# A change to a kernel

A Trainium2 kernel in Tile. Each change is traced through the code before it is run; then its result is given, and at the end why.

## The inputs

From the reference program:

~~~python
D_MODEL = 1024
BATCH = 1
SEQ = 256
DEPTH = 2
GRID_W = 64
CTX_LEN = 256
EPS = 1e-6
NA_HEAD_DIM = 64
NA_HEADS = D_MODEL // (2 * NA_HEAD_DIM)
NA_WIN_ROWS = 8
NA_WIN_COLS = 16
NA_W = NA_HEADS * NA_HEAD_DIM
GDN_HEAD_DIM = 128
GDN_HEADS = D_MODEL // (2 * GDN_HEAD_DIM)
GDN_W = GDN_HEADS * GDN_HEAD_DIM
GDN_CONV = 5
GDN_CHUNK = 64
EVEN_IN = 3 * NA_W + 4 * GDN_W + 4 * GDN_HEADS
EVEN_MIX = NA_W + GDN_W
MLA_V = 128
MLA_HEADS = D_MODEL // MLA_V
MLA_NOPE = 128
MLA_ROPE = 64
MLA_Q_RANK = 384
MLA_KV_RANK = 256
MLA_IN = MLA_Q_RANK + MLA_KV_RANK + MLA_ROPE
MLA_QBLOCK = 128
ROPE_THETA = 10000.0
PEER_KEYS = 128
PEER_EXPERTS = PEER_KEYS * PEER_KEYS
PEER_HEADS = 8
PEER_TOPK = 16
PEER_DKEY = 256
PEER_BLOCK = 128
N_EVEN = (DEPTH + 1) // 2
N_ODD = DEPTH // 2
CHUNK = 64
D_FF = 2816
CONV_W = D_MODEL
CONV_K = 3
CONV_GROUPS = 16
POOL_W = D_MODEL
POOL_WINDOWS = (2, 4, 8, 16)
POOL_GROUPS = len(POOL_WINDOWS)
POOL_GC = POOL_W // POOL_GROUPS
N_BRANCH = 2
def setup_inputs(seed=0):
    out = dict(first_inputs(seed))
    for name, value in second_inputs(seed + 1).items():
        if name != "x":
            out[name + "_2"] = value
    return out
def setup_inputs(seed=0):
    import zlib
    import numpy as np
    out = dict(_drawn_inputs(seed))
    spreads = {}
    factors = {'norm1_g': 4.111,
     'gdn_norm_g': 5.408,
     'na_rpb': 8.0,
     'mla_q_g': 8.0,
     'mla_kv_g': 8.0,
     'b_gate_2': 8.0,
     'b_pool_group_2': 6.739}
    for name, (base, spread) in spreads.items():
        noise = np.random.default_rng([zlib.crc32(name.encode()), seed]).standard_normal(out[name].shape)
        drawn = base * np.exp(spread * noise) if base else spread * noise
        out[name] = jnp.asarray(drawn.astype(out[name].dtype))
    for name, factor in factors.items():
        out[name] = (out[name] * factor).astype(out[name].dtype)
    return out
~~~

## The kernel

This version passes the check below. Parts that the changes do not touch are left out, as marked.

~~~python
import math
from contextlib import ExitStack, contextmanager
import numpy as np
import concourse.bass as bass
import concourse.tile as tile
from concourse import mybir
from concourse._compat import with_exitstack
F32 = mybir.dt.float32
F32R = mybir.dt.float32r
F16 = mybir.dt.float16
BF16 = mybir.dt.bfloat16
I32 = mybir.dt.int32
# ... lines 13 to 16 left out
P = 128
# ... lines 18 to 195 left out
def tile_blocks(ctx: ExitStack, tc: tile.TileContext, A, out, stop=None, dbg=None):
# ... lines 197 to 199 left out
    pps = ctx.enter_context(tc.tile_pool(name="ps", bufs=4, space=bass.MemoryType.PSUM))
    pdr = ctx.enter_context(tc.tile_pool(name="dr", bufs=1, space=bass.MemoryType.DRAM))
    scopes = [(base, {"H": 2, "T2": 4, "S": 24}, {"raw": (None, 0), "hl": (None, 0, 0)})]
    @contextmanager
    def phase(name, raw=0, hl=0, hw=1024, side="left", **tags):
        halt = False
        def pool(n):
            return tc.tile_pool(name=n, bufs=1, reuse_waits="tile", side=side)
        with pool(name + "w") as w, pool(name) as p:
            e = (p, tags, {"raw": (w, raw), "hl": (w, hl, hw)})
            scopes.append(e)
            try:
                yield
            except _Stop:
                halt = True
            scopes.remove(e)
        if halt:
            raise _Stop
    def stream(kind, skip=0):
        return [s[2][kind] for s in reversed(scopes) if s[2][kind][1]][skip]
    def T(tag, shape, dt=F32):
        uid[0] += 1
        for p, tags, _ in reversed(scopes):
            if tag in tags:
                return p.tile(shape, dt, tag=tag, name=f"t{uid[0]}", bufs=tags[tag])
        raise KeyError(tag)
    def const(shape, dt=F32, at=-1):
        uid[0] += 1
        return scopes[at][0].tile(shape, dt, tag=f"c{uid[0]}", name=f"c{uid[0]}", bufs=1)
    def PS(tag="b"):
        uid[0] += 1
        return pps.tile([P, 512], F32, tag=tag, name=f"p{uid[0]}")
# ... lines 232 to 237 left out
    def mm(o, l, r, first=True, last=True):
        nc.tensor.matmul(o, l, r, start=first, stop=last)
# ... lines 240 to 243 left out
    def tt(o, a, b, op, e=None):
        (e or nc.vector).tensor_tensor(o, a, b, op)
# ... lines 246 to 250 left out
    def stt(o, a, s, b, op0, op1):
        nc.vector.scalar_tensor_tensor(o, a, s, b, op0=op0, op1=op1)
    def f(ap):
        return ap.bitcast(F32)
    def load(src, n=2048, skip=0):
        uid[0] += 1
        w, raw = stream("raw", skip)
        t = w.tile([P, 2048], F32, tag="raw", name=f"w{uid[0]}", bufs=raw)
        nc.sync.dma_start(t[:, :n], src)
        return t
    def hl_part(raw, s, m, e=None):
        w, hl, hw = stream("hl")
        uid[0] += 1
        hi = w.tile([P, hw], F32R, tag="whi", name=f"wh{uid[0]}", bufs=hl)
        lo = w.tile([P, hw], F32R, tag="wlo", name=f"wl{uid[0]}", bufs=hl)
        i = nc.scalar.copy(hi[:, :m], raw[:, s : s + m])
        if pin[0]:
            tc.keep_in_program_order(i)
        tt(lo[:, :m], raw[:, s : s + m], f(hi[:, :m]), ALU.subtract, e)
        return hi, lo
    pin = [False]
    def feed(srcs, look):
        def parts():
            for src, n, e in srcs:
                raw = src() if callable(src) else load(src, n)
                hw = stream("hl")[2]
                for s in range(0, n, hw):
                    yield hl_part(raw, s, min(hw, n - s), e)
        it = parts()
        q = []
        def get():
            while len(q) <= look:
                p = next(it, None)
                if p is None:
                    break
                q.append(p)
            hi, lo = q.pop(0)
            return lambda s, w: (hi[:, s : s + w], lo[:, s : s + w])
        return get
    class Slab:
        def __init__(self, src, n=2048, gran=1024, e=None):
            raw = load(src, n)
            self.gran = gran
            self.parts = [hl_part(raw, s, min(gran, n - s), e) for s in range(0, n, gran)]
        def __call__(self, s, w):
            k, r = divmod(s, self.gran)
# ... lines 297 to 308 left out
    def split(dst, src):
        nc.scalar.copy(dst[0], src)
        tt(dst[1], src, f(dst[0]), ALU.subtract)
    def newton(v, n, scale, out_scale=1.0, v2=None):
# ... lines 313 to 315 left out
        else:
            stt(m, v, EPS, v2, ALU.add, ALU.add)
# ... lines 318 to 322 left out
        stt(t, t, -0.5 * c, y, ALU.mult, ALU.mult)
        stt(y, t, 1.5 * c, y, ALU.add, ALU.mult)
        tt(t, m, y, ALU.mult)
        tt(t, t, y, ALU.mult)
        stt(t, t, -10.0 / 3.0 * c**2, t, ALU.add, ALU.mult)
        stt(y, t, 5.0 * c**4, y, ALU.add, ALU.mult)
        return y
    def rstd_of(srcs, dim, scr):
        n = len(srcs)
        ss = T("S", [P, n])
        for k, s in enumerate(srcs):
            nc.scalar.activation(scr(k), s, AF.Square, accum_out=ss[:, k : k + 1])
        return newton(ss, n, 1.0 / dim)
    cst = const([P, C_N])
# ... lines 337 to 340 left out
    condT = const([P, 8, 2])
    nc.sync.dma_start(condT, A["cond"])
    n1 = const([P, 2, 8])
    n2 = const([P, 2, 8])
    nc.sync.dma_start(n1, A["n1"])
    nc.sync.dma_start(n2, A["n2"])
    sel2 = const([5, 2])
    nc.gpsimd.memset(sel2, 1.0)
    tt(sel2[:4, :], ident[:4, 0:2], ident[:4, 2:4], ALU.add)
    cact = const([P, 8, 2])
# ... lines 351 to 389 stand in the diff
            W = load(A["ada_w"][l, 2 * n + kh], 2048, kh)
# ... lines 391 to 413 stand in the diff
        return t
    def norm_T(srcs, dst, dim, xtag, groups=None, gain=None, at=0):
        n = len(srcs)
        xa = T(xtag, [P, n, dim])
        rs = rstd_of(srcs, dim, lambda k: xa[:, k, :])
        for k, s in enumerate(srcs):
            ts(xa[:, k, :], s, rs[:, k : k + 1], ALU.mult)
        w = n * P
        for j in range(dim // P):
            ps = PS("ab"[j % 2])
            for k in range(n):
                tp(ps[:, k * P : (k + 1) * P], xa[:, k, j * P : (j + 1) * P])
            h, o = dst[:, j, at * P : at * P + w]
            if gain is not None:
                g = gain[:, j : j + 1]
                nc.scalar.activation(h, ps[:, :w], AF.Copy, scale=g)
                stt(o, ps[:, :w], g, f(h), ALU.mult, ALU.subtract)
            else:
                tmp = T("T2", [P, 512])
                for c0, c1, s, b in groups(j):
                    nc.scalar.activation(tmp[:, c0:c1], ps[:, c0:c1], AF.Identity, bias=b, scale=s)
                nc.vector.tensor_copy(h, tmp[:, :w])
                tt(o, tmp[:, :w], f(h), ALU.subtract)
    def mod_tile(R, t, l, which, c, dst, xtag):
        ss = T("S", [P, 2])
        xa = T(xtag, [P, 1024])
        for n in range(2):
            ns = slice(n * 512, (n + 1) * 512)
            nc.scalar.activation(xa[:, ns], R[:, t, ns], AF.Square, scale=1.0 / 32, accum_out=ss[:, n : n + 1])
        rs = newton(ss[:, 0:1], 1, 1.0, 1.0, ss[:, 1:2])
        for n in range(2):
            ns = slice(n * 512, (n + 1) * 512)
            ts(xa[:, ns], R[:, t, ns], rs, ALU.mult)
# ... lines 447 to 449 left out
            tmp = T("T2", [P, 512])
            for j in range(4):
                sc = adaS[l][:, 2 * which + 1, 4 * n + j, c : c + 1]
                sh = adaS[l][:, 2 * which, 4 * n + j, c : c + 1]
# ... lines 454 to 456 left out
            tt(o, h4(tmp), f(h), ALU.subtract)
    def mod_groups(l, which, conds=(0, 1)):
        def g(j):
            sc, sh = adaS[l][:, 2 * which + 1, j, :], adaS[l][:, 2 * which, j, :]
            return [(256 * k, 256 * k + 256, sc[:, c : c + 1], sh[:, c : c + 1]) for k, c in enumerate(conds)]
        return g
    def proj_tok(wsrc, lhs, tiles, sink, nb=2, after=None, head=()):
        srcs = [lambda r=r: r for r in head] + [wsrc[i] for i in range(len(head), 2 * nb)]
        get = feed([(s, 2048, None) for s in srcs], 0)
        for n in range(nb):
            ws = [get() for _ in range(4)]
# ... lines 468 to 474 left out
    def stat_tile(ps, W, off, rhs, nk=8):
        for k in range(nk):
            mm3(ps, W(off + k * P, P), rhs[k] if isinstance(rhs, list) else rhs[:, k, :], k == 0, k == nk - 1)
    def softmax_rows(s, nk, mx, scale, tag="T2"):
# ... lines 479 to 482 left out
        nc.scalar.activation(p[:, :nk], s, AF.Exp, bias=nm, scale=scale, accum_out=sm)
        ri = T("S", [P, 1])
        nc.vector.reciprocal(ri, sm)
        ts(p[:, :nk], p[:, :nk], ri, ALU.mult)
        return p
    def h4(ap):
        return ap.rearrange("p (h d) -> p h d", d=P)
    def bc4(ap):
# ... lines 491 to 497 stand in the diff
        nc.sync.dma_start(cw, A["conv"])
        ones = const([P, P], F32, 1)
        nc.gpsimd.memset(ones, 1.0)
        rq = const([P, 16], F32, 1)
        gt = const([P, 4, 2, 2, 4], F32, 1)
        S3 = [P, 4, 2, 4]
        xg, e, z, z2, pl, g, be, t0, ngc, egc, kdc, bnd = (const(S3, F32, 1) for _ in range(12))
        al = const([P, 8], F32, 1)
        identb = const([P, P], BF16, 1)
        nc.gpsimd.tensor_copy(identb, ident)
        mneg = [const([P, 4, P], BF16, 1) for _ in range(2)]
        for d in range(2):
            tri = cst[:, None, C_TRI + d * P : C_TRI + (d + 1) * P].to_broadcast([P, 4, P])
# ... lines 511 to 513 left out
        def gates_head():
            for d in range(2):
                a = gdv[:, None, 8 + 4 * d : 12 + 4 * d].to_broadcast([P, 4, 4])
# ... lines 517 to 521 left out
        def gates():
# ... lines 523 to 540 left out
            stt(F(pl), F(pl), 2.0, F(z), ALU.mult, ALU.mult)
            ts(al, al, -1.0, ALU.mult)
            yield
            stt(F(g), F(xg), 0.0, F(pl), ALU.max, ALU.add)
            yield
            for d in range(2):
                tt(g[:, :, d, :], g[:, :, d, :], al[:, None, 4 * d : 4 * d + 4].to_broadcast([P, 4, 4]), ALU.mult)
            yield
        kt = T("T8", [P, 4, 512])
        qs = T("T8", [P, 4, 512])
# ... lines 551 to 553 left out
        with W1():
# ... lines 555 to 558 left out
            get = feed(srcs, 2)
            ps = PS()
            stat_tile(ps, get(), 0, hT)
            gr = T("T2", [16, 512])
            nc.scalar.copy(gr, ps[:16, :])
# ... lines 564 to 576 left out
            def conv_post(j, o):
                if j < 8:
                    sq = T("T2", [P, 512])
                    nc.scalar.activation(sq, o, AF.Square)
                    for t in range(4):
                        mm(ss[:, j * 4 + t : j * 4 + t + 1], sq[:, HS(t)], ones[:, 0:1])
                else:
# ... lines 584 to 586 left out
                    nc.scalar.copy(vk[:, :, HS(j - 8)], h4(pt))
            for j in range(12):
                W = get()
# ... lines 590 to 592 left out
                xp = T("G2", [P, 2, 260])
                nc.gpsimd.memset(xp[:, :, 0:2], 0.0)
                nc.gpsimd.memset(xp[:, :, 258:260], 0.0)
                nc.scalar.copy(xp[:, :, 2:258], ps.rearrange("p (s t) -> p s t", s=2))
                if j == 8:
                    kn = T("T8", [P, 4, 512])
                    vk = T("T8", [P, 4, 512])
# ... lines 600 to 608 left out
                ac = T("G2", [P, 2, 256])
                ts(ac, xp[:, :, 0:256], cw[:, j, 0:1], ALU.mult)
                for k in range(1, 5):
                    stt(ac, xp[:, :, k : k + 256], cw[:, j, k : k + 1], ac, ALU.mult, ALU.add)
                o = (qs, kt)[j // 4][:, j % 4, :] if j < 8 else T("G2", [P, 512])
                nc.scalar.activation(o, ac.rearrange("p s t -> p (s t)"), AF.Silu)
                post.append(lambda j=j, o=o: conv_post(j, o))
                if j > 0:
                    for _ in range(3):
                        next(gstep, None)
            knT = T("T8", [P, 4, 512])
            for j in range(8):
                W = get()
                ps = PS("ab"[j % 2])
# ... lines 623 to 668 left out
        def na_thread():
# ... lines 670 to 677 left out
            for hp in range(4):
# ... lines 679 to 684 left out
                for part in (1, 0):
                    nk = 2 if part == 0 else 4
# ... lines 687 to 732 left out
        def prep(t):
            U = T("H" if t < 2 else "U" if t == 2 else "T16", [P, 2, 4, 512])
# ... lines 735 to 752 left out
        def inv_thread(t):
# ... lines 754 to 758 left out
            U = [units[t, d] for d in D2]
# ... lines 760 to 778 left out
            for b in range(1, 7):
# ... lines 780 to 788 left out
                for d in D2:
# ... lines 790 to 792 left out
                    tt(U[d][2], U[d][2], pp, ALU.subtract)
# ... lines 794 to 800 left out
        def chain_pre(us):
            wk = {}
            for t, d in us:
                kg = T("G2", [P, 512])
                tt(h4(kg), h4(kn[:, t, :]), bc4(egc[:, t, d, :]), ALU.mult, nc.gpsimd)
                pw = PS("a")
                for h in range(4):
                    mm(pw[:, HS(h)], kg[:, HS(h)], units[t, d][2][:, HS(h)])
                wk[t, d] = T("G2", [P, 512])
                nc.scalar.activation(wk[t, d], pw, AF.Copy, scale=-1.0)
            return wk
        def chain(us, wk, last=False):
            first = wk is None
            us_, kes = {}, {}
            for t, d in us:
                PP = units[t, d][2]
                pu = PS("a")
                for h in range(4):
                    mm(pu[:, HS(h)], PP[:, HS(h)], vk[:, t, HS(h)], True, first)
                    if not first:
                        mm(pu[:, HS(h)], wk[t, d][:, HS(h)], state[d][:, HS(h)], False, True)
                u = us_[t, d] = T("G2", [P, 512])
                tt(h4(u), h4(pu), bc4(be[:, t, d, :]), ALU.mult)
            sn = {}
            for t, d in us:
                if last:
                    break
                ke = kes[t, d] = T("G2", [P, 512])
# ... lines 829 to 832 left out
            if not first:
                for t, d in us:
                    pq = PS("a")
                    for h in range(4):
                        mm(pq[:, HS(h)], qs[:, h, HS(t)], state[d][:, HS(h)])
# ... lines 838 to 840 left out
                    else:
                        qd = T("G2", [P, 512])
# ... lines 843 to 845 left out
            for t, d in us:
# ... lines 847 to 849 left out
                for h in range(4):
                    mm(pe[:, HS(h)], kes[t, d][:, HS(h)], us_[t, d][:, HS(h)])
# ... lines 852 to 856 left out
            for t, d in us:
                po = PS("a")
                for h in range(4):
                    mm(po[:, HS(h)], units[t, d][3][:, HS(h)], us_[t, d][:, HS(h)])
                if t not in oacc:
                    oacc[t] = units[t, d][0]
                    nc.scalar.copy(oacc[t], po)
                else:
                    tt(oacc[t], oacc[t], po, ALU.add)
            yield
        yT = []
        def gdn_out(ts_):
            n = len(ts_)
            m = T("S", [P, 4 * n])
            for k, t in enumerate(ts_):
                scr = T("G2", [P, 512])
# ... lines 873 to 883 left out
            for k, t in enumerate(ts_):
                gzt = T("G2", [P, 512])
                nc.sync.dma_start(gzt, gz[:, t, :])
                yb = T("G2", [P, 512])
# ... lines 888 to 891 left out
            if not yT:
                yT.append(Pair("H", [P, 8, 512]))
            for k, t in enumerate(ts_):
# ... lines 895 to 897 left out
                split(yT[0][:, 4:8, HS(t)], h4(pt))
            yield
        def chain_thread():
            while not ready >= {0, 1}:
                yield
            yield from chain([(0, 0), (1, 1)], None)
            wk = chain_pre([(1, 0), (0, 1)])
            yield
            yield from chain([(1, 0), (0, 1)], wk)
            yield from gdn_out([0, 1])
            while not na_done[0]:
                yield
            for hp in range(4):
                split(yT[0][:, hp, :], yN[:, hp, :])
                yield
            while not ready >= {2, 3}:
                yield
            wk = chain_pre([(2, 0), (3, 1)])
            wk.update(chain_pre([(3, 0), (2, 1)]))
            yield
            yield from chain([(2, 0), (3, 1)], wk)
            yield from chain([(3, 0), (2, 1)], wk, True)
            yield from gdn_out([2, 3])
# ... lines 921 to 933 stand in the diff
                    if th in live and next(th, "end") == "end":
                        live = [x for x in live if x is not th]
                        if th is ad:
                            head = [load(A["w_o0"][q]) for q in range(2)]
        if dbg is not None and "yT" in dbg:
            with phase("tapy", T16=1):
                y = T("T16", [P, 8, 512])
                for k in range(8):
                    tt(y[:, k, :], f(yT[0].hi[:, k, :]), f(yT[0].lo[:, k, :]), ALU.add)
                tap("yT", y)
        done("gdn")
        return yT[0], head
    def residual(R, g_of, wsrc, yT, tiles, after=None, head=()):
        def sink(n, t, ps):
            ns = slice(n * 512, (n + 1) * 512)
            y = T("T2", [P, 512])
            tt(y, ps, g_of(t)[:, ns], ALU.mult)
            tt(R(t)[:, ns], R(t)[:, ns], y, ALU.add)
        proj_tok(wsrc, yT, tiles, sink, 2, after, head)
    i16 = cst[:, C_I16 : C_I16 + 16]
    def peer(l, hT, nt, gd, ud, npre):
# ... lines 955 to 961 stand in the diff
        iota = const([P, P, 8], F16)
        nc.gpsimd.iota(iota, [[1, P], [0, 8]], base=0, channel_multiplier=0, allow_small_or_imprecise_dtypes=True)
        i1T, i2T, ghT, glH = (const([P, Tn], F16) for _ in range(4))
        glT = const([P, Tn])
        v16 = T("T4", [P, nt, 8, 2, 16])
        x16 = T("T4", [P, nt, 8, 2, 16], U32)
        sk = T("T8", [P, 2048])
        nc.sync.dma_start(sk, A["psk"][l])
        def scores(j, qy):
            ps = PS("a")
            for t in range(nt):
                mm(ps[:, HS(t)], qy[:, HS(t)], sk[:, HS(j)])
            S = T("T2", [P, 512])
            nc.scalar.copy(S[:, :Tn], ps[:, :Tn])
            for t in range(nt):
# ... lines 977 to 984 left out
        def put(j, src):
            nonlocal prev
            qy = T("T2", [P, 512])
            nc.scalar.copy(qy[:, :Tn], src)
# ... lines 989 to 991 left out
        if nt == 4:
            Ws = [Slab(A["pq"][l, s]) for s in range(2)]
            pss = [PS() for _ in range(4)]
# ... lines 995 to 1001 left out
        else:
            for j, ps in enumerate(pairs_by_token([A["pq"][l, 0], A["pq"][l, 1]], hT)):
# ... lines 1004 to 1011 left out
        def router(t):
            xf = T("T1", [P, 2, 16, 8], F16)
            nc.gpsimd.tensor_copy(xf.rearrange("p q a h -> p h q a"), x16[:, t])
            cd = T("T2", [P, 8, 64])
            s1, s2 = v16[:, t, :, 0, :], v16[:, t, :, 1, :]
            tt(cd[:, :, 0:16], s1[:, :, 0:1].to_broadcast([P, 8, 16]), s2, ALU.add)
            for a0, a1, w, o in ((1, 4, 8, 16), (4, 8, 4, 40), (8, 16, 1, 56)):
                na = a1 - a0
                tt(
                    cd[:, :, o : o + na * w].rearrange("p h (a b) -> p h a b", b=w),
                    s1[:, :, a0:a1, None].to_broadcast([P, 8, na, w]),
                    s2[:, :, None, 0:w].to_broadcast([P, 8, na, w]),
# ... lines 1024 to 1027 left out
            cd2 = T("T2", [P, 8, 64])
# ... lines 1029 to 1038 left out
            tt(ga, cv, cv[:, :, 0:1].to_broadcast([P, 8, 16]), ALU.subtract)
# ... lines 1040 to 1044 left out
            tt(gk, gk, sm[:, None, :].to_broadcast([P, 16, 8]), ALU.mult)
            W8 = T("T2", [P, 4, P])
# ... lines 1047 to 1051 left out
            tt(bv, c, m, ALU.subtract)
            stt(av, c, 32.0, av, ALU.is_ge, ALU.add)
            stt(av, c, 40.0, av, ALU.is_ge, ALU.add)
            tt(m, av, m, ALU.add)
            stt(bv, av, -8.0, bv, ALU.mult, ALU.add)
            ts(av, c, 44.0, ALU.is_ge)
            for th in (48.0, 52.0, 56.0):
                stt(av, c, th, av, ALU.is_ge, ALU.add)
            tt(m, av, m, ALU.add)
            stt(bv, av, -4.0, bv, ALU.mult, ALU.add)
            ts(av, c, 16.0, ALU.is_ge)
            tt(sel[:, 0, :], av, m, ALU.add)
            stt(sel[:, 1, :], av, -16.0, bv, ALU.mult, ALU.add)
            for k in range(2):
                yield
                oh = T("T4", [P, 16, P], F16)
                tt(oh, sel[:, k, None, :].to_broadcast([P, 16, P]), iota16, ALU.is_equal)
                o4 = oh.rearrange("p a (k h) -> p a k h", h=8)
                tt(o4, o4, xf[:, k, :, None, :].to_broadcast([P, 16, 16, 8]), ALU.mult)
# ... lines 1071 to 1078 left out
            nc.scalar.copy(i1T[:, HS(t)], pt[:, HS(0)])
            nc.scalar.copy(i2T[:, HS(t)], pt[:, HS(1)])
            nc.scalar.activation(ghT[:, HS(t)], pt[:, HS(2)], AF.Copy, scale=GSC)
            stt(glT[:, HS(t)], pt[:, HS(2)], GSC, ghT[:, HS(t)], ALU.mult, ALU.subtract)
            nc.gpsimd.tensor_copy(glH[:, HS(t)], glT[:, HS(t)])
        iota16 = const([P, 16, P], F16)
        nc.gpsimd.tensor_copy(
            iota16.rearrange("p a (b c) -> p a b c", c=8), iota[:, 0:16, None, :].to_broadcast([P, 16, 16, 8])
        )
        st = [None]
        def gbuild(gb):
            tb, g2 = divmod(gb, 4)
# ... lines 1091 to 1093 left out
            oh = T("T8", [P, 4, P, 8], F16)
            def bt(k):
                return k[:, None, t0 : t0 + 8].to_broadcast([P, P, 8])
# ... lines 1097 to 1104 left out
            for q in range(2):
                ps = PS("ab"[q])
                for r in range(4):
                    k = 4 * q + r
                    mm(ps[:, HS(r)], oh[:, 1, :, k], oh[:, 2, :, k], True, False)
                    mm(ps[:, HS(r)], oh[:, 1, :, k], oh[:, 3, :, k], False, True)
# ... lines 1111 to 1114 left out
            if g2 == 3:
                nc.sync.dma_start(gd[tb], st[0].rearrange("p a b -> p (a b)"))
        def ahead():
            part = None
            for c, k in pre.items():
                for e in range(4):
                    if e % 2 == 0:
                        raw = load(A["pu"][l, 2 * c + e // 2])
# ... lines 1123 to 1128 left out
        def u_ahead():
            it = next(gen, None)
# ... lines 1131 to 1137 left out
            nc.sync.dma_start(ud[k, :, e * Tn : (e + 1) * Tn], a)
        late = 16 // nt
        rate = (4 * npre - late) / (16 * nt + 6) * 1.0001
# ... lines 1141 to 1146 left out
        for _ in router(0):
            fill(1.0)
        for t in range(nt):
            nxt = router(t + 1) if t + 1 < nt else iter(())
            for k in range(16):
                fill(1.0)
                gbuild(16 * t + k)
                if k % 2:
                    next(nxt, None)
            for _ in nxt:
# ... lines 1157 to 1163 stand in the diff
        acc = None
        HG = {}
        pv4 = {}
        def u_part(c, s):
            if s == 0:
                HG[c] = T(big, [P, 4, 2, Tn], F32R)
                HG[c, "g"] = T("T8" if nt == 4 else "T4", [P, ntb, P])
                nc.sync.dma_start(HG[c, "g"], gd[:, :, HS(c)].rearrange("b p e -> p b e"))
            if c not in pre:
                W = Slab(A["pu"][l, 2 * c + s])
            elif s == 0:
                HG[c, "a"] = load(ud[pre[c]], 4 * Tn)
            for e in range(2):
                k = 2 * s + e
                if c in pre:
                    a = HG[c, "a"][:, k * Tn : (k + 1) * Tn]
                else:
                    ps = PS()
                    stat_tile(ps[:, :Tn], W, e * 1024, hT)
                    a = T("T2", [P, 512])[:, :Tn]
                    nc.scalar.activation(a, ps[:, :Tn], AF.Gelu)
                av = a.rearrange("p (b t) -> p b t", t=32)
                tt(av, av, HG[c, "g"][:, :, k * 32 : (k + 1) * 32], ALU.mult)
                split((HG[c][:, k, 0, :], HG[c][:, k, 1, :]), a)
        def v_part(c, hf, acc):
            v_tiles(c, hf, acc, Slab(A["pv"][l, 2 * c + hf]), range(nt))
        def v_tiles(c, hf, acc, W, tiles):
            for t in tiles:
                if nt == 4:
                    ps = PS("a")
                elif c == 0:
                    ps = pv4[t, hf] = PS("a")
                else:
                    ps = pv4[t, hf]
                for k in range(4):
                    mm3(
# ... lines 1200 to 1202 left out
                        k == 0 and (nt == 4 or c == 0),
                        k == 3 and (nt == 4 or c == 31),
                    )
                if nt == 4:
                    o = acc[:, t, hf * 512 : (hf + 1) * 512]
                    if c == 0:
                        nc.vector.tensor_copy(o, ps)
# ... lines 1210 to 1225 stand in the diff
                v_tiles(31, hf, acc, Ws[hf], [t])
        if nt == 4:
            return lambda t, n: acc[:, t, n * 512 : (n + 1) * 512]
        return lambda t, n: pv4[t, n]
    def peer_add(R, g_of, y, tiles):
        for t in tiles:
            for n in range(2):
                ns = slice(n * 512, (n + 1) * 512)
                w = T("T2", [P, 512])
                tt(w, y(t, n), g_of(t)[:, ns], ALU.mult)
                tt(R(t)[:, ns], R(t)[:, ns], w, ALU.add)
    def front():
        levb = const([P, 14, P], BF16)
        with phase("W3", 2):
            return front_body(levb)
    def front_body(levb):
        pin[0] = True
        W1 = phase("W1", 0, 4)
        W1.__enter__()
        with phase("A0", 2, T16=2):
            R = T("T16", [P, 4, 1024])
            for n in range(2):
                ada_direct(0, n)
# ... lines 1249 to 1255 stand in the diff
            nc.sync.dma_start(lf, A["cst"][:, C_LEV:].rearrange("p (n c) -> p n c", c=P))
            nc.gpsimd.tensor_copy(levb, lf)
            tap("h0", f(hT.hi))
            done("h0")
        @contextmanager
        def inner():
# ... lines 1262 to 1268 stand in the diff
            gb = []
            def after():
                nc.sync.dma_start(R, A["x"])
                gb.extend(gate_b(0, 2, c) for c in range(2))
            residual(lambda t: R[:, t, :], lambda t: gb[t // 2], A["w_o0"], yT, range(4), after, head)
            tap("xm0", R)
            done("xm0")
            nc.sync.dma_start(rd, R)
            pin[0] = False
            h2 = Pair("H", [P, 8, 512])
# ... lines 1279 to 1291 stand in the diff
            nc.sync.dma_start(R, rd)
            gb = [gate_b(0, 5, c, "T4") for c in range(2)]
            for t in range(4):
                peer_add(lambda t: R[:, t, :], lambda t: gb[t // 2], y, [t])
                mod_tile(R, t, 1, 0, t // 2, hT, "T4")
            tap("xl0", R)
            done("xl0")
            for tiles, src, kt, w, c0 in ((range(4), A["mwa"], 3, 320, 384), ((2, 3), A["mwb"], 2, 384, 0)):
                n = 8 * w
                ws = []
                for s in range(0, n, kt * w):
                    m = min(kt * w, n - s)
                    ws.append(hl_part(load(src[:, s : s + m], m), 0, m))
                for i, t in enumerate(tiles):
                    ps = PS("ab"[i % 2])
                    for k in range(8):
                        hi, lo = ws[k // kt]
                        o = k % kt * w
                        mm3(ps[:, :w], hT[:, k, HS(t)], (hi[:, o : o + w], lo[:, o : o + w]), k == 0, k == 7)
                    nc.scalar.copy(pm[:, t, c0 : c0 + w], ps[:, :w])
# ... lines 1312 to 1321 stand in the diff
        nc.sync.dma_start(qg, A["mqg"])
        nc.sync.dma_start(kg, A["mkg"])
        cq = Pair("Q4", [P, 3, 256])
        ckv = Pair("K4", [P, 2, 512])
        norm_T([pm[:, t, 384:640] for t in range(4)], ckv, 256, "T4", None, kg)
        norm_T([pm[:, t, :384] for t in (2, 3)], cq, 384, "T4", None, qg)
        def do_rope(dst, src, t, nh):
            c = rope[:, t, None, 0:64].to_broadcast([P, nh, 64])
            tt(dst, src, c, ALU.mult)
            tmp = T("T2", [P, 512])[:, : nh * 64].rearrange("p (h c) -> p h c", c=64)
            for q in range(2):
                for r in range(2):
                    a = slice(q * 32 + r * 16, q * 32 + r * 16 + 16)
                    b = slice(q * 32 + (1 - r) * 16, q * 32 + (1 - r) * 16 + 16)
                    tt(
                        tmp[:, :, a],
                        src[:, :, b],
                        rope[:, t, None, 64 + a.start : 64 + a.stop].to_broadcast([P, nh, 16]),
# ... lines 1340 to 1344 left out
        W = Slab(A["muk"])
        for c in range(8):
            ps = PS("ab"[c % 2])
            for k in range(2):
                mm3(ps, W(c * 256 + k * P, P), ckv[:, k, :], k == 0, k == 1)
            nc.scalar.copy(kn[:, c, :], ps)
        krT = const([P, 512])
        pt = PS()
        for t in range(4):
            kr = T("T2", [P, 2, 64])
            src = pm[:, t, None, 640:704]
# ... lines 1356 to 1361 left out
        nc.scalar.copy(krT, pt)
        W = Slab(A["muqr"], 1536, 512)
        qrT = const([P, 4, 256])
        raws = []
        for t in range(2):
# ... lines 1367 to 1369 left out
            raw = T("T2", [P, 8, 64])
            nc.scalar.copy(raw, ps.rearrange("p (h c) -> p h c", c=64))
            raws.append(raw)
        qn = T("T8", [P, 8, 256])
        for s in range(2):
            W = Slab(A["muq"][s], 1536, 768)
            for c in range(4):
                ps = PS("ab"[c % 2])
                for k in range(3):
                    mm3(ps[:, :256], W(c * 384 + k * P, P), cq[:, k, :], k == 0, k == 2)
                nc.scalar.copy(qn[:, 4 * s + c, :], ps[:, :256])
        for t in range(2):
            qr = T("T2", [P, 8, 64])
            do_rope(qr, raws[t], t, 8)
# ... lines 1384 to 1386 left out
            nc.scalar.copy(qrT[:, :, HS(t)], h4(pt))
        W = Slab(A["muv"])
        for n in range(2):
            for t in range(4):
                ps = PS("ab"[t % 2])
                for k in range(2):
                    mm3(ps, ckv[:, k, HS(t)], W(n * 1024 + k * 512, 512), k == 0, k == 1)
# ... lines 1394 to 1400 stand in the diff
            for qt in range(2):
                ps = PS()
                mm(ps, qn[:, h, HS(qt)], kn[:, h, :], True, False)
                mm(ps, qrT[r, h // 2, HS(qt)], krT[r, :], False, True)
                mx = T("S", [P, 1])
                nc.vector.tensor_reduce(mx, ps, AX.X, ALU.max)
                p.append(softmax_rows(ps, 512, mx, scale, "P2"))
            return p
        def attend(h, p):
            PT = T("T4", [P, 4, 256])
            for qt in range(2):
# ... lines 1412 to 1414 left out
                nc.scalar.copy(PT[:, :, HS(qt)], h4(pt))
            py = PS("a")
            for k in range(4):
                mm(py[:, :256], vt[:, k, HS(h)], PT[:, k, :], k == 0, k == 3)
            split(yT[:, h, :], py[:, :256])
        with phase("C2", P2=4):
# ... lines 1421 to 1436 stand in the diff
        def sink(n, t, ps):
            ns = slice(n * 512, (n + 1) * 512)
            y = T("T2", [P, 512])
            tt(y, ps, g[:, ns], ALU.mult)
            tt(X[:, t, ns], X[:, t, ns], y, ALU.add)
            if n == 1:
                mod_tile(X, t, 1, 1, 1, h2, "T4")
        proj_tok(A["mwo"], yT, range(2), sink)
        tap("xm1", X)
        done("xm1")
        return X, h2
    def peer1(X, h2):
        gd = pdr.tile([8, P, 4096], F32, tag="gd1", name="gd1")
        ud = pdr.tile([12, P, 1024], F32, tag="ud1", name="ud1")
        dense = peer(1, h2, 2, gd, ud, 12)
        with phase("D2", T8=4, T4=4):
            y = dense()
            ctx.enter_context(phase("E", side="right", T8=2, T4=3))
            g = gate_b(1, 5, 1)
            pre = const([P, 6, 8])
            nc.sync.dma_start(pre, A["pre"])
            return first_edge(X, y, g, pre), pre
    def first_edge(X, y, g, pre):
        pg = post(6)
        hT = Pair("T8", [P, 8, 256])
        for t in range(2):
            ss = T("S", [P, 2])
            for n in range(2):
                ns = slice(n * 512, (n + 1) * 512)
                w = T("T2", [P, 512])
                tt(w, y(t, n), g[:, ns], ALU.mult)
                tt(X[:, t, ns], X[:, t, ns], w, ALU.add)
                sq = T("T2", [P, 512])
# ... lines 1470 to 1473 left out
            stt(X[:, t, :], X[:, t, :], rs, pg, ALU.mult, ALU.mult)
            if dbg is not None and "xf" in dbg:
                nc.sync.dma_start(dbg["xf"][:, t, :], X[:, t, :])
            pre_tile(X, t, 0, pre, hT)
# ... lines 1478 to 1480 left out
    def post(k):
        t = T("T4", [P, 1024])
        nc.sync.dma_start(t, A["post"][k : k + 1, :].to_broadcast([P, 1024]))
        return t
    def pre_tile(X, t, k, pre, hT, ss=None):
        if ss is None:
            ss = T("S", [P, 2])
            for n in range(2):
                sq = T("T2", [P, 512])
# ... lines 1490 to 1493 left out
        xa = T("T4", [P, 1024])
        for n in range(2):
# ... lines 1496 to 1500 left out
            for j in range(4):
                g = pre[:, k, 4 * n + j : 4 * n + j + 1]
                h, o = hT[:, 4 * n + j, HS(t)]
                nc.scalar.activation(h, ps[:, HS(j)], AF.Copy, scale=g)
                stt(o, ps[:, HS(j)], g, f(h), ALU.mult, ALU.subtract)
    def edge(X, y, k, half, pre):
        pg = post(k)
        hT = Pair("T8", [P, 8, 256]) if k < 5 else None
        for t in range(2):
            ss, s2 = T("S", [P, 2]), T("S", [P, 2])
            for n in range(2):
                sq = T("T2", [P, 512])
                nc.scalar.activation(sq, y(t, n), AF.Square, scale=1.0 / 32, accum_out=ss[:, n : n + 1])
            rs = newton(ss[:, 0:1], 1, 1.0, 0.5 if half else 1.0, ss[:, 1:2])
            for n in range(2):
                ns = slice(n * 512, (n + 1) * 512)
                w = T("T2", [P, 512])
                stt(w, y(t, n), rs, pg[:, ns], ALU.mult, ALU.mult)
                tt(X[:, t, ns], X[:, t, ns], w, ALU.add)
                if hT is not None:
                    sq = T("T2", [P, 512])
# ... lines 1522 to 1524 left out
            if hT is not None:
                pre_tile(X, t, k + 1, pre, hT, s2)
# ... lines 1527 to 1531 left out
        ps = PS()
# ... lines 1533 to 1535 left out
    def pairs_by_token(srcs, hT):
        Ws = [Slab(src, e=nc.gpsimd) for src in srcs]
        z = {}
        for t in range(2):
            for q, W in enumerate(Ws):
                ps = token_tile(W, hT, t)
                z[q, t] = T("T2", [P, 256])
                nc.scalar.copy(z[q, t], ps[:, :256])
# ... lines 1544 to 1549 left out
    def ffn(X, l, k, pre, hT):
        w = 2 * l + k
        acc = {(t, n): None for t in range(2) for n in range(2)}
        def gated(pg, pu, n):
            a = T("T2", [P, 256])[:, :n]
# ... lines 1555 to 1557 left out
        def up(s):
# ... lines 1559 to 1562 left out
            ap = T("A2", [P, 2, 256], F32R)
            split((ap[:, 0, :], ap[:, 1, :]), gated(pg[:, :256], pu[:, :256], 256))
            return ap
        def up_tokens(slabs):
            Ws = [Slab(A["fgu"][w, s], e=nc.gpsimd) for s in slabs]
            at = {}
# ... lines 1569 to 1594 left out
        with phase(f"F{w}", A2=6):
# ... lines 1596 to 1605 left out
            return edge(X, lambda t, n: acc[t, n], 3 * l + 2 * k, True, pre)
    def hybrid(X, l, pre, hv, gaT, hT):
        with phase(f"Y{l}", C8=4, P2=4, X2=2):
            return hybrid_body(X, l, pre, hv, gaT, hT)
    def hybrid_body(X, l, pre, hv, gaT, hT):
        cnt = const([P, 4, 256])
# ... lines 1612 to 1616 left out
        def cv_post(i, pc, pv):
            cs = T("T2", [P, 256])
            nc.scalar.copy(cs, pc)
# ... lines 1620 to 1622 left out
            ac = T("T2", [P, 256])
            ts(ac, u[:, 0:256], hvc(16, i), ALU.mult)
            stt(ac, u[:, 1:257], hvc(24, i), ac, ALU.mult, ALU.add)
            stt(ac, u[:, 2:258], hvc(32, i), ac, ALU.mult, ALU.add)
            return ac
        def bp_post(i, ac, pb, pp):
# ... lines 1629 to 1633 left out
            nc.scalar.copy(prev[:, 16:], pp)
# ... lines 1635 to 1640 left out
            dd = T("T2", [P, 256])
            tt(dd, prev[:, 16:], cnt[:, g, :], ALU.mult)
            tt(dd, dd, p0[:, 16:], ALU.subtract)
# ... lines 1644 to 1651 left out
        ac = cv_post(0, next(pcs), next(pcs))
        bp_post(0, ac, next(pcs), next(pcs))
# ... lines 1654 to 1666 left out
        pT = Pair("T8", [P, 8, 256])
        W = Slab(A["hpg"][l])
        for g in range(4):
            for co in range(2):
                ps = PS("ab"[co])
# ... lines 1672 to 1680 left out
                tmp = T("T2", [P, 256])
# ... lines 1682 to 1684 left out
        for s in range(4):
            Wc = Slab(A["hco"][l, s])
            pcs = []
            for c in range(2):
                ps = PS("ab"[c])
                stat_tile(ps[:, :256], Wc, c * 1024, cT)
                ya = T("T2", [P, 256])
# ... lines 1692 to 1694 left out
            for c in range(2):
                ps = PS("ab"[c])
                stat_tile(ps[:, :256], Wp, c * 1024, pT)
                yp = T("T2", [P, 256])
# ... lines 1699 to 1705 left out
        return edge(X, lambda t, n: res[t, n], 3 * l + 1, False, pre)
    def second(X, y=None):
        hv = const([P, 2, 56])
        nc.sync.dma_start(hv, A["hv"])
        if y is None:
            pre = const([P, 6, 8])
            nc.sync.dma_start(pre, A["pre"])
            hT = Pair("T8", [P, 8, 256])
            for t in range(2):
                pre_tile(X, t, 0, pre, hT)
        else:
            hT, pre = y
        gaT = T("H", [P, 2, 8, 256])
        for l in range(2):
            hT = ffn(X, l, 0, pre, hT)
            tap(f"f1_{l}", X)
            hT = hybrid(X, l, pre, hv, gaT, hT)
            tap(f"mx_{l}", X)
            hT = ffn(X, l, 1, pre, hT)
            tap(f"f2_{l}", X)
    rd = pdr.tile([P, 4, 1024], F32, tag="rd", name="rd")
    try:
        if stop == "second":
            X = T("H", [P, 2, 1024])
            nc.sync.dma_start(X, A["xf_in"])
            ctx.enter_context(phase("G", 3, 5, side="right"))
            ctx.enter_context(phase("E", side="right", T8=2, T4=3))
# ... lines 1733 to 1741 stand in the diff
    except _Stop:
        pass
def kernel(**inputs):
    import concourse.bacc as _bacc
    import concourse.tile as _tile
    from concourse.bass_utils import run_bass_kernel_spmd as _run
    arrays = _layout({k: np.asarray(v) for k, v in inputs.items()})
    nc = _bacc.Bacc("TRN2", target_bir_lowering=False, num_devices=1)
    A = {
# ... lines 1751 to 1759 left out
~~~

## The check

Each version is built for the chip and then run in the instruction-level simulator with its race detector on. The run must end, and the outputs must be finite and agree with the reference within bounds. A version can fail by a data race, a semaphore race, a deadlock, NaN or inf, wrong values, a read of memory that it has not written, or a refusal by the build. The simulator fills memory that was never written with NaN and refuses most reads of bytes that still belong to an earlier tile. Tile gives a tile its slot at its first write; tiles of one tag take their slots in the order in which the code first writes them, while other ready work may be reordered; a deadlock over slots is found when the kernel is built.

## Change 1, to the kernel above

~~~diff
--- before.py
+++ after.py
@@ -351,39 +351,48 @@
     nc.scalar.activation(cact, condT, AF.Silu)
     ada_d = [pdr.tile([2, 6144], F32, tag=f"ada{l}", name=f"ada{l}") for l in range(2)]
     adaS = [const([P, 4, 8, 2]) for _ in range(2)]
-    def ada_cond(at):
-        c = const([P, 156], F32R, at)
-        nc.gpsimd.memset(f(c), 0.0)
-        c4 = c[:, :32].rearrange("p (k c) -> p k c", c=4)
-        nc.scalar.copy(c4[:, :, 0:2], cact)
-        tt(c4[:, :, 2:4], cact, f(c4[:, :, 0:2]), ALU.subtract)
-        return c
-    def ada_out(l, n, ps, split_cond, tag):
-        row = T(tag, [5, 512])
-        if split_cond:
-            nc.scalar.copy(row[:4], ps[:4])
+    ones1 = const([P, 3])
+    nc.gpsimd.memset(ones1, 1.0)
+    nc.gpsimd.memset(ones1[:, 1:2], 0.0)
+    def ada_put(l, n, po, c0):
+        v, hf = divmod(n, 2)
+        s = {0: 0, 1: 1, 3: 2, 4: 3}[v]
+        o = adaS[l][:, s, hf * 4 : hf * 4 + 4, c0:]
+        i = po[:, :8].rearrange("p (a b) -> p a b", b=2)[:, :, c0:]
+        if s in (1, 3):
+            g = (n1, n2)[s // 2][:, l, hf * 4 : hf * 4 + 4, None].to_broadcast([P, 4, 2 - c0])
+            stt(o, i, 1.0, g, ALU.add, ALU.mult)
         else:
-            nc.gpsimd.memset(row, 0.0)
-            nc.scalar.copy(row[:2], ps[:2])
-        nc.sync.dma_start(row[4:5, :], A["ada_b"][l : l + 1, n * 512 : (n + 1) * 512])
-        v, hf = divmod(n, 2)
-        po = PS()
-        if v in (2, 5):
-            mm(po[:2, :], sel2, row)
-            ro = T(tag, [2, 512])
-            nc.scalar.copy(ro, po[:2, :])
-            nc.sync.dma_start(ada_d[l][:, n * 512 : (n + 1) * 512], ro)
-        else:
-            for q in range(4):
-                mm(po[:, 2 * q : 2 * q + 2], row[:, q * P : (q + 1) * P], sel2)
-            s = {0: 0, 1: 1, 3: 2, 4: 3}[v]
-            o = adaS[l][:, s, hf * 4 : hf * 4 + 4, :]
-            i = po[:, :8].rearrange("p (a b) -> p a b", b=2)
-            if s in (1, 3):
-                g = (n1, n2)[s // 2][:, l, hf * 4 : hf * 4 + 4, None].to_broadcast([P, 4, 2])
-                stt(o, i, 1.0, g, ALU.add, ALU.mult)
+            nc.vector.tensor_copy(o, i)
+    def ada_thread(blocks, acc_tag, row_tag, raws):
+        for l, n, c0 in blocks:
+            acc = T(acc_tag, [P, 2, 512])
+            nc.gpsimd.memset(acc[:, c0:, :], 0.0)
+            for c in range(c0, 2):
+                nc.sync.dma_start(acc[0:1, c, :], A["ada_b"][l : l + 1, n * 512 : (n + 1) * 512])
+            for k, w in enumerate(raws(l, n)):
+                for c in range(c0, 2):
+                    stt(acc[:, c, :], w, cact[:, k, c : c + 1], acc[:, c, :], ALU.mult, ALU.add)
+                if k % 2:
+                    yield
+            v = n // 2
+            po = PS()
+            if v in (2, 5):
+                m = 2 - c0
+                if c0:
+                    mm(po[:1, :], ones1[:, 0:1], acc[:, 1, :])
+                else:
+                    mm(po[:2, :], ones1[:, 0:2], acc[:, 0, :], True, False)
+                    mm(po[:2, :], ones1[:, 1:3], acc[:, 1, :], False, True)
+                ro = T(row_tag, [2, 512])
+                nc.scalar.copy(ro[:m], po[:m, :])
+                nc.sync.dma_start(ada_d[l][c0:, n * 512 : (n + 1) * 512], ro[:m])
             else:
-                nc.vector.tensor_copy(o, i)
+                for q in range(4):
+                    for c in range(c0, 2):
+                        mm(po[:, 2 * q + c : 2 * q + c + 1], acc[:, c, HS(q)], ones1[:, 0:1])
+                ada_put(l, n, po, c0)
+            yield
     def ada_direct(l, n):
         ps = PS()
         for kh in range(2):
@@ -391,23 +400,14 @@
             for k in range(4):
                 k8 = kh * 4 + k
                 mm(ps[:2], cact[:, k8, :], W[:, k * 512 : (k + 1) * 512], k8 == 0, k8 == 7)
-        ada_out(l, n, ps, False, "T2")
-    def ada_thread(blocks, condR, tag):
-        get = feed([(A["ada_w"][l, 2 * n + q], 2048, None) for l, n in blocks for q in range(2)], 1)
-        nk = stream("hl")[2] // 512
-        for l, n in blocks:
-            ps = PS()
-            for q in range(8 // nk):
-                W = get()
-                for k in range(nk):
-                    k8 = nk * q + k
-                    c = condR[:, 4 * k8 : 4 * k8 + P]
-                    h, o = W(k * 512, 512)
-                    mm(ps, c, h, k8 == 0, False)
-                    mm(ps, c, o, False, k8 == 7)
-                if q == 8 // nk - 1:
-                    ada_out(l, n, ps, True, tag)
-                yield
+        row = T("T2", [5, 512])
+        nc.gpsimd.memset(row, 0.0)
+        nc.scalar.copy(row[:2], ps[:2])
+        nc.sync.dma_start(row[4:5, :], A["ada_b"][l : l + 1, n * 512 : (n + 1) * 512])
+        po = PS()
+        for q in range(4):
+            mm(po[:, 2 * q : 2 * q + 2], row[:, q * P : (q + 1) * P], sel2)
+        ada_put(l, n, po, 0)
     def gate_b(l, v, c, tag="T4"):
         t = T(tag, [P, 1024])
         nc.sync.dma_start(t, ada_d[l][c : c + 1, v * 1024 : (v + 1) * 1024].to_broadcast([P, 1024]))
@@ -491,7 +491,7 @@
         return ap[:, :, None].to_broadcast([P, 4, P])
     def HS(h):
         return slice(h * P, (h + 1) * P)
-    def even_mixer(hT, condR, levb, W1):
+    def even_mixer(hT, levb, W1):
         gdv = const([P, 144], F32, 1)
         nc.sync.dma_start(gdv, A["gdv"].to_broadcast([P, 144]))
         cw = const([P, 12, 5], F32, 1)
@@ -921,13 +921,18 @@
         def then(*gens):
             for gn in gens:
                 yield from gn
-        with phase("A2", 0, 3, 512, T8=1, U=1, T4=3, S0=2, S1=2, G2=10):
+        with phase("A2", AD=2, T8=1, U=1, T4=3, S0=2, S1=2, G2=10):
             yN = T("T8", [P, 4, 512])
             for t in (egc, kdc, bnd):
                 nc.scalar.activation(F(t), F(t), AF.Exp)
-            ab = [(0, n) for n in range(4, 12)] + [(1, n) for n in range(4)]
+            def raws(l, n):
+                for kh in range(2):
+                    w = load(A["ada_w"][l, 2 * n + kh])
+                    for k in range(4):
+                        yield w[:, k * 512 : (k + 1) * 512]
+            ab = [(0, n, 0) for n in range(4, 10)]
             i0, i1 = then(inv_thread(0), inv_thread(2)), then(inv_thread(1), inv_thread(3))
-            na, ad, ch = na_thread(), ada_thread(ab, condR, "G2"), chain_thread()
+            na, ad, ch = na_thread(), ada_thread(ab, "AD", "G2", raws), chain_thread()
             live = [i0, na, ad, na, ad, ch, i1, na, ad, na]
             while live:
                 for th in list(live):
@@ -955,7 +960,7 @@
         pre = {(2 * k + 1) * 32 // (2 * npre): k for k in range(npre)}
         with phase(f"R{l}", T16=2 if nt == 4 else 1, T8=2 if nt == 4 else 3, T4=3, T1=6, TG=1, M=4, UA=2):
             peer_route(l, hT, nt, gd, ud, pre)
-        return lambda: peer_dense(l, hT, nt, gd, ud, pre)
+        return lambda side=(): peer_dense(l, hT, nt, gd, ud, pre, iter(side))
     def peer_route(l, hT, nt, gd, ud, pre):
         Tn = nt * P
         npre = len(pre)
@@ -1157,7 +1162,7 @@
                 pass
         for _ in range(late + 1):
             u_ahead()
-    def peer_dense(l, hT, nt, gd, ud, pre):
+    def peer_dense(l, hT, nt, gd, ud, pre, side):
         Tn = nt * P
         big = "T16" if nt == 4 else "T8"
         ntb = Tn // 32
@@ -1210,16 +1215,17 @@
                     else:
                         tt(o, o, ps, ALU.add)
         for c in range(32):
-            if c < 32:
-                u_part(c, 0)
+            u_part(c, 0)
             if c == 1 and nt == 4:
                 acc = T("T16", [P, 4, 1024])
-            if 0 < c < 32:
+            if c > 0:
                 v_part(c - 1, 0, acc)
-            if c < 32:
-                u_part(c, 1)
-            if 0 < c < 32:
+                next(side, None)
+            next(side, None)
+            u_part(c, 1)
+            if c > 0:
                 v_part(c - 1, 1, acc)
+                next(side, None)
         Ws = [Slab(A["pv"][l, 62 + hf]) for hf in range(2)]
         for t in range(nt):
             for hf in range(2):
@@ -1249,7 +1255,6 @@
             nc.sync.dma_start(R, A["x"])
             for n in range(2, 4):
                 ada_direct(0, n)
-            condR = ada_cond(0)
             hT = Pair("H", [P, 8, 512])
             norm_T([R[:, k, :] for k in range(4)], hT, D, "T16", mod_groups(0, 0))
             lf = T("T16", [P, 14, P])
@@ -1262,7 +1267,7 @@
             with phase("A1", G2=8):
                 yield
             W1.__exit__(None, None, None)
-        yT, head = even_mixer(hT, condR, levb, inner)
+        yT, head = even_mixer(hT, levb, inner)
         ctx.enter_context(phase("G", 3, 5, side="right"))
         with phase("A3", T4=2):
             R = T("T16", [P, 4, 1024])
@@ -1279,13 +1284,20 @@
             for t in range(4):
                 mod_tile(R, t, 0, 1, t // 2, h2, "T8")
             tap("h2_0", f(h2.hi))
-            return h2, condR
+            return h2
     def peer0(h2):
         gd = pdr.tile([16, P, 4096], F32, tag="gd", name="gd0")
         ud = pdr.tile([12, P, 2048], F32, tag="ud", name="ud0")
         dense = peer(0, h2, 4, gd, ud, 12)
         with phase("B2", T16=4, T8=2, T4=4):
-            y = dense()
+            def raws(l, n):
+                for q in range(4):
+                    w = T("T4", [P, 1024])
+                    nc.sync.dma_start(w, A["ada_w"][l, 2 * n + q // 2, :, q % 2 * 1024 : (q % 2 + 1) * 1024])
+                    for k in range(2):
+                        yield w[:, k * 512 : (k + 1) * 512]
+            ab = [(0, 10, 0), (0, 11, 0)] + [(1, n, n > 3) for n in range(12)]
+            y = dense(ada_thread(ab, "T4", "T2", raws))
             hT = Pair("T16", [P, 8, 512])
             R = T("H", [P, 4, 1024])
             pm = T("H", [P, 4, 704])
@@ -1312,10 +1324,10 @@
             tap("pm", pm)
             done("pm")
         return R, pm
-    def mla(R, pm, condR):
+    def mla(R, pm):
         with phase("C", T16=2, T8=3, T4=3, Q4=2, K4=2):
-            return mla_body(R, pm, condR)
-    def mla_body(R, pm, condR):
+            return mla_body(R, pm)
+    def mla_body(R, pm):
         rope = const([P, 2, P])
         nc.sync.dma_start(rope, A["rope"].rearrange("p (t c) -> p t c", t=2))
         qg, kg = const([P, 3]), const([P, 2])
@@ -1394,7 +1406,6 @@
                 nc.vector.tensor_copy(vt[:, t, n * 512 : (n + 1) * 512], ps)
         yT = Pair("T8", [P, 8, 256])
         scale = 192.0**-0.5
-        ad = ada_thread([(1, n) for n in range(4, 12)], condR, "T2")
         def scores(h):
             r = slice(64 * (h % 2), 64 * (h % 2) + 64)
             p = []
@@ -1421,16 +1432,10 @@
             prev = None
             for h in range(8):
                 p = scores(h)
-                for _ in range(2):
-                    next(ad, None)
                 if prev is not None:
                     attend(h - 1, prev)
-                for _ in range(2):
-                    next(ad, None)
                 prev = p
             attend(7, prev)
-            for _ in ad:
-                pass
         X = R[:, 2:4, :]
         g = gate_b(1, 2, 1)
         h2 = Pair("H", [P, 8, 256], True)
@@ -1733,9 +1738,9 @@
             second(X)
         else:
             with phase("A", T16=1, T8=5):
-                h2, condR = front()
+                h2 = front()
             R, pm = peer0(h2)
-            X, h2 = mla(R, pm, condR)
+            X, h2 = mla(R, pm)
             y = peer1(X, h2)
             done("xf")
             second(X, y)
~~~

### Trace

1. Inventory in diff order.
 - `ada_cond`, `ada_out` go; new const `ones1` [P,3], `ada_put`, and a new `ada_thread` with an `acc` tile [P,2,512], `po` in PSUM tag "b", and writes to `adaS` and `ada_d`.
 - `ada_direct` gets the row path inline, `row` [5,512] in T2.
 - `even_mixer` loses `condR`.
 - Phase A2 drops raw/hl arguments (0,3,512), gains AD=2; local `raws` uses `load`; blocks are (0,4..9).
 - `peer` and `peer_dense` gain `side`; the c loop gains `next(side, None)`.
 - `front_body`, `mla` and `mla_body` lose `condR`; `peer0` passes a 14-block thread using T4 and T2; the mla thread goes.

2. Does `ones1` hold the right pattern? Memset 1.0, then column 1 to 0.0, gives [1,0,1]. `ones1[:, 0:2]` is [1,0] and sends the column sums of `acc[:, 0, :]` to row 0. `ones1[:, 1:3]` is [0,1] and adds those of `acc[:, 1, :]` to row 1. The first matmul has start True, the second False, on the same 2 partitions and the same 512 columns, so every bit is set and the second accumulates (the Trainium skill, PSUM page). One output is 512 fp32, exactly one bank. For c0=1, `ones1[:, 0:1]` gives one row at `po[:1]`, copied to `ro[:1]` and DMAed to `ada_d[l][1:, ...]`, also one row.

3. Is the accumulation the same mathematics? `stt(acc[:, c, :], w, cact[:, k, c : c + 1], acc[:, c, :], ALU.mult, ALU.add)` forms w·cact per partition, and the later matmul with ones sums partitions. `ada_direct` contracts `cact[:, k8, :]` with `W[:, k*512...]`, k8 = 4kh+k. In A2, `enumerate` gives k = 4kh + k as `raws` yields. In peer0, q=3 reads `2n+1`, columns 1024:2048, giving k 6 and 7: the same blocks. Bias: `acc[:, c0:, :]` is zeroed, then the DMA replaces partition 0 only, so the sum over partitions holds the bias once. Memset, DMA and stt overlap on a tile, so the tracked dependencies order them. Operands are fp32 in SBUF, starting at partition 0, and the output equals the input elementwise.

4. Column path. `mm(po[:, 2*q + c : ...+1], acc[:, c, HS(q)], ones1[:, 0:1])` has lhsT [128,128], rhs [128,1], output [128,1]. Does each start=True spoil the earlier columns? It clears bits, not data (the Trainium skill, PSUM page), and no column is accumulated later. For c0=0 all 8 columns are written before `po[:, :8]` is read; for c0=1 columns 1,3,5,7 are written and `[:, :, c0:]` selects exactly those. `ada_put` broadcasts g to [P,4,2-c0], matching o and i. One PSUM input only. `HS` is defined later in the same function but before the generators run.

5. c0 is `n > 3`, a bool. `range(True, 2)` iterates 1, `2 - c0` is 1, and a slice from True indexes as 1. No printed line rejects it; a small builder risk remains.

6. Who reads what cond 0 no longer supplies? For l=1, n 4..11 write only c=1. Readers: `gate_b(1, 2, 1)`, `gate_b(1, 5, 1)`, `mod_tile(X, t, 1, 1, 1, h2, "T4")`, all c=1. `mod_tile(R, t, 1, 0, t // 2, ...)` reads both conditions at slots 0,1, from n 0..3, which have c0 False. The gap is never read in printed code.

7. Is each value made before its reader? A2 makes (0,4..9): gate v=2 for A3's `gate_b(0, 2, c)`, and slots 2,3 for `mod_tile(R, t, 0, 1, ...)`. `gate_b(0, 5, c, "T4")` needs n 10, 11, now the first two blocks of the dense thread. Count: each block yields at k=1,3,5,7 and once at the end, 5; 14 blocks give 70. Calls: c=0 makes 1, c=1..31 make 3 each, total 94. The 70th call falls at c=23 (1+69), before any reader after `dense`. The A2 loop runs until `live` is empty, so its 6 blocks finish too.

8. Slots in A2. `load` takes `stream("raw")`: A2 has raw 0, so the nearest is W3 with 2. One raw tile is live at a time. After the thread ends, `head` fills both raw slots and keeps them until A3. The thread now ends after 30 yields instead of about 96, so head is held earlier. Would another A2 thread load then? `gdn_out` uses a direct DMA into G2, the chain threads none; `na_thread` and `inv_thread` are partly left out, so no line shows a load. AD holds one live tile of 2. `ro` uses G2 only for n=4,5, and its first write depends on nothing that needs a later G2 tile.

9. Does anything in A2 still want the removed hl stream? The old user was the thread's `feed`; `split` does not use it. The phase nearest would be missing only for unseen lines.

10. Slots in B2. T4=4: `acc` plus one `w` live at a time in code order. Dense at nt=4 uses T8 for "g", T16, T2 and raw, not T4. A block writes acc, w0, w1, w2, w3: can w3 be stuck behind acc? That would need a strict ring, but Tile allocates from a free pool, and w0 is released after its two k steps, so w3 takes a freed slot. `ro` in T2 and `po` in "b" are taken and released between dense parts; u_part keeps no T2 or "b" tile across the `next(side)` points. V accumulators for nt=4 live in "a" and are evacuated. Neither crosses.

11. Space. A2 loses 3·2·2 KiB = 12 KiB of hi/lo and gains 2·4 KiB = 8 KiB; `condR` (624 bytes) goes, `ones1` needs 12 bytes. T4 in B2 already holds 4 KiB tiles. Nothing grows.

12. `peer1` calls `dense()`: `side=()` gives `iter(())`, and `next(..., None)` is harmless. Dropping `if c < 32` alters nothing in range(32). `ada_direct` handles n 0..3 only, so v is 0 or 1 and the lookup in `ada_put` succeeds; its row has zeros in rows 2,3, bias in 4, as before. All changed signatures match their calls.

13. Weighing. No fault followed from the printed lines. The riskiest new access is the deferred `ada_d[0]` / `adaS[1]` data read just after the dense stage; the 94 calls against 70 yields close it. Remaining risk lies in unseen lines of the A2 threads and in the bool slice. The forecast is that the version will pass.

Verdict before the run: it passes the check (chance of passing: 86 in 100).

### Result

The version passed the check.

## Why change 1 passed

A near version produced NaN or inf:

~~~text
NonfiniteError: ada1_77 has 131072 nan elements, 100%
~~~

From that version to this one:

~~~diff
--- before.py
+++ after.py
@@ -1222,4 +1222,5 @@
                 v_part(c - 1, 0, acc)
                 next(side, None)
+            next(side, None)
             u_part(c, 1)
             if c > 0:
~~~

The easiest place to break is the pacing of the side thread. `next(side, None)` never drains the generator, and no loop finishes it after dense, so the c loop must supply enough calls. `ab` has 2 + 12 = 14 blocks. Each takes 5 resumes: four at `if k % 2: yield`, and a fifth that runs the `po` matmuls and the write of `ada_d` or `adaS`. That makes 70. The version calls once at c=0 and three times for c=1..31, 94 in all, and the 70th call falls at c=23.

The near version lacks the unconditional `next(side, None)` before `u_part(c, 1)`, which leaves 2 × 31 = 62 calls. Block b (from 0) is written at resume 5b+5. (1, 9) is done at 60, while (1, 10) needs 65 and (1, 11) needs 70. Both have v = 5, so columns 5120 to 6143 of `ada_d[1]` are never written. Their only reader in the printed code is `gate_b(1, 5, 1)`, which broadcasts 1024 columns to 128 partitions. That is 131072 elements, all NaN, matching the message for `ada1_77`.

The deciding rule comes from the code (70 resumes are needed) and from the check (unwritten memory is NaN).

On a chip. No chip run of this version is shown, and a pass in the simulator leaves that open.

The trace in hindsight. The forecast was right. Step 7 decided it: 14 × 5 = 70 resumes against 1 + 31 × 3 = 94 calls, the 70th at c=23; the recount agrees. Step 13 names `ada_d[0]` and `adaS[1]` as the access at risk, but `ada_d[0]` is finished by call 10; the exposed tail is `ada_d[1]`, n = 10 and 11, read in `peer1`. The closing count covers it too. The result settles for the simulator the bool slice of step 5, the free-slot argument of step 10 and the unseen A2 lines. Steps 8 and 9 rested partly on left-out lines.

To carry over. When work moves into a generator advanced by `next(side, None)` with no drain afterwards, count the resumes needed up to the last write, count the calls the host loop makes, and find who reads the last blocks.
